# A change to a kernel

A Trainium2 kernel in raw Bass. Each change is traced through the code before it is run; then its result is given, and at the end why.

## The inputs

From the reference program:

~~~python
D_MODEL = 1024
BATCH = 1
SEQ = 512
DEPTH = 2
GRID_W = 64
CTX_LEN = 256
N_MIXERS = 2
HEAD_DIM = 64
N_Q_HEADS = D_MODEL // HEAD_DIM
N_KV_HEADS = N_Q_HEADS // 4
GQA_GROUP = N_Q_HEADS // N_KV_HEADS
Q_DIM = N_Q_HEADS * HEAD_DIM
KV_DIM = N_KV_HEADS * HEAD_DIM
WINDOW = 128
ATTN_BLOCK = 128
ROPE_THETA = 10000.0
ROPE_AXIS_DIM = HEAD_DIM // 2
CONV_WIDTH = 3
D_FF_DENSE = 2816
N_EXPERTS = 8
TOP_K = 2
D_FF_EXPERT = 3584
MOE_BLOCK = 128
LN_EPS = 1e-5
MASK_VALUE = -1e30
DEEPNORM_ALPHA = (2 * DEPTH) ** 0.25
DEEPNORM_BETA = (8 * DEPTH) ** -0.25
N_ATTN_LAYERS = (DEPTH + N_MIXERS - 1) // N_MIXERS
N_CONV_LAYERS = DEPTH // N_MIXERS
N_DENSE_LAYERS = (DEPTH + 1) // 2
N_MOE_LAYERS = DEPTH // 2
kernel_name = 'hybrid_window_gqa_shortconv_moe_dit'
_drawn_inputs = setup_inputs
def setup_inputs(seed: int = 0) -> dict:
    key = jax.random.key(seed)
    ks = jax.random.split(key, 22)
    D = D_MODEL
    def nrm(k, shape, scale):
        return jax.random.normal(k, shape, jnp.float32) * scale
    return {
        'x': nrm(ks[0], (BATCH, SEQ, D), 1.0),
        'c': nrm(ks[1], (BATCH, D), 1.0),
        'ctx': nrm(ks[2], (BATCH, CTX_LEN, D), 1.0),
        'c_ctx': nrm(ks[3], (D,), 1.0),
        'w_mod': nrm(ks[4], (DEPTH, D, 6 * D), 0.5 * D ** -0.5),
        'b_mod': nrm(ks[5], (DEPTH, 6 * D), 0.01),
        'ln_g': 1.0 + nrm(ks[6], (DEPTH, 2, D), 0.02),
        'ln_b': nrm(ks[7], (DEPTH, 2, D), 0.02),
        'attn_w_qkv': nrm(ks[8], (N_ATTN_LAYERS, D, Q_DIM + 2 * KV_DIM), D ** -0.5),
        'attn_w_o': nrm(ks[9], (N_ATTN_LAYERS, Q_DIM, D), Q_DIM ** -0.5 * DEEPNORM_BETA),
        'attn_sink': nrm(ks[10], (N_ATTN_LAYERS, N_Q_HEADS), 0.5),
        'conv_w_in': nrm(ks[11], (N_CONV_LAYERS, D, 3 * D), D ** -0.5),
        'conv_w': nrm(ks[12], (N_CONV_LAYERS, CONV_WIDTH, D), CONV_WIDTH ** -0.5),
        'conv_w_out': nrm(ks[13], (N_CONV_LAYERS, D, D), D ** -0.5 * DEEPNORM_BETA),
        'ffn_w1': nrm(ks[14], (N_DENSE_LAYERS, D, D_FF_DENSE), D ** -0.5),
        'ffn_w3': nrm(ks[15], (N_DENSE_LAYERS, D, D_FF_DENSE), D ** -0.5),
        'ffn_w2': nrm(ks[16], (N_DENSE_LAYERS, D_FF_DENSE, D), D_FF_DENSE ** -0.5 * DEEPNORM_BETA),
        'moe_router': nrm(ks[17], (N_MOE_LAYERS, D, N_EXPERTS), D ** -0.5),
        'moe_w1': nrm(ks[18], (N_MOE_LAYERS, N_EXPERTS, D, D_FF_EXPERT), D ** -0.5),
        'moe_w3': nrm(ks[19], (N_MOE_LAYERS, N_EXPERTS, D, D_FF_EXPERT), D ** -0.5),
        'moe_w2': nrm(ks[20], (N_MOE_LAYERS, N_EXPERTS, D_FF_EXPERT, D), D_FF_EXPERT ** -0.5 * DEEPNORM_BETA),
    }
def setup_inputs(seed=0):
    import zlib
    import numpy as np
    out = dict(_drawn_inputs(seed))
    spreads = {}
    factors = {'ctx': 6.689, 'c_ctx': 3.238, 'b_mod': 6.411, 'attn_sink': 64.0}
    for name, (base, spread) in spreads.items():
        noise = np.random.default_rng([zlib.crc32(name.encode()), seed]).standard_normal(out[name].shape)
        drawn = base * np.exp(spread * noise) if base else spread * noise
        out[name] = __import__('jax').numpy.asarray(drawn.astype(out[name].dtype))
    for name, factor in factors.items():
        out[name] = (out[name] * factor).astype(out[name].dtype)
    return out
~~~

## The kernel

This version passes the check below. Parts that the changes do not touch are left out, as marked.

~~~python
from contextlib import ExitStack, contextmanager
import concourse.bass as bass
from concourse import mybir
F32 = mybir.dt.float32
F32R = mybir.dt.float32r
I32 = mybir.dt.int32
U32 = mybir.dt.uint32
ALU = mybir.AluOpType
ACT = mybir.ActivationFunctionType
AX = mybir.AxisListType
P = 128
D = 1024
# ... lines 13 to 15 left out
HD = 64
# ... lines 17 to 19 left out
NE = 8
# ... lines 21 to 67 left out
RC = {"ones": (0, 128), "upper": (128, 256), "iota": (256, 264), "base": (264, 272)}
N_RC = 272
class Turns:
# ... lines 71 to 75 left out
        for i, per in self.levels:
# ... lines 77 to 85 left out
    def counted(self, i, per):
        before = dict(self.at)
# ... lines 88 to 95 left out
    def loop(self, eng, count, per, start=0):
        before = dict(self.at)
# ... lines 98 to 107 left out
def program(nc, small, xT_in, ctxT_in, rope, maskin, rconst, lnrow, w_mod, w_pre, w_moe, out):
    with ExitStack() as ctx:
# ... lines 110 to 192 left out
        HT = put("ht", [P, 4, D], F32, o_al)
        XTH = put("xth", [P, KD, CAP], F32R, o_xz)
        XTL = put("xtl", [P, KD, CAP], F32R, o_xz + 8192)
        XR = put("xr", [P, 4, D], F32, r2)
# ... lines 197 to 208 left out
        RT = put("rt", [P, N_RC], F32, r2 + 45088)
# ... lines 210 to 227 left out
        MM = put("mm", [P, 4, NE], F32, o + 1760)
# ... lines 229 to 262 left out
        PS = ctx.enter_context(nc.psum_tensor("ps", [P, 8, 512], F32))
        xg_d = nc.dram_tensor("dispatched_x", [N_ROWS, D], F32).ap()
# ... lines 265 to 294 left out
        mask_ready, pos_full, gate_in, gate_exp = map(sem, ("choice_ready", "pos_full", "gate_in", "gate_exp"))
        wra_ready, wsum_ready, spread_full, ht_ready, xr_ready = map(sem, (
            "router_scaled", "router_sums", "affine_rows_full", "ht_ready", "xr_ready"))
        tr_full, tr_free = sem("rows_full"), sem("rows_free")
        dest_ready, routed, back_ready = sem("dest_ready"), sem("routed"), sem("gather_rows_ready")
        piece_read = [sem(f"piece_read_{n}") for n in ("up_first", "up_second", "down_first", "down_second")]
        zero_ready, zeroed, scattered = sem("zero_ready"), sem("zeroed"), sem("scattered")
# ... lines 302 to 322 left out
        ones = RT[:, 0:P]
        upper = RT[:, P:2 * P]
# ... lines 325 to 488 left out
        def attention_pe(pe, second_done):
            pe.wait_ge(rope_done, 8)
            pe.wait_ge(kv_ready, 3)
            def scores(s):
# ... lines 493 to 496 left out
                def part(f, c, n, keys):
                    rows_ = slice(HD * f, HD * f + HD)
                    at = score_at(s, f, c)
                    return pe.matmul(PSF[:, at:at + BLK * n], Q[rows_, j, b * BLK:(b + 1) * BLK], keys[rows_],
                                     start=True, stop=True, skip_group_check=True)
# ... lines 502 to 515 left out
            def row_sums(t):
                pe.wait_ge(rs_ready, t + 1)
                for q in range(2):
                    for f in range(2):
                        h = batch_cols(t).start + 2 * q + f
                        ins = pe.matmul(PSF[HD * f:HD * f + HD, ROWS_AT + q * BLK:ROWS_AT + (q + 1) * BLK],
                                        RS[:, h:h + 1].to_broadcast([P, HD]), ident, start=True, stop=True,
                                        skip_group_check=True, tile_position=(0, HD * f))
# ... lines 524 to 531 left out
            def values(p, chunks):
                b, kp, n = p // 8, p % 8 // 4, n_keys(p)
                for c in chunks:
                    for f in range(2):
# ... lines 536 to 538 left out
                        ins = pe.matmul(PS[HD * f:HD * f + HD, 7, (p % 2) * BLK:(p % 2 + 1) * BLK], v,
                                        PTS[p % 2][:, n * f + c, :], start=(c == 0), stop=(c == n - 1),
                                        skip_group_check=True, tile_position=(0, HD * f))
# ... lines 542 to 660 left out
        def _(pool):
# ... lines 662 to 700 left out
            for i in range(4):
                pool.wait_ge(ht_ready, i + 1)
                for c in range(2):
                    pool.indirect_dma_start(xg_d[:, :], bass.IndirectOffsetOnAxis(ap=DI[:, c, i:i + 1], axis=0),
                                            HT[:, i, :], None).then_inc(scattered, 16)
# ... lines 706 to 741 left out
        def _(act):
# ... lines 743 to 941 left out
            for i in range(4):
                act.wait_ge(tr_full, i + 1)
                act.activation(XR[:, i, :].rearrange("p (b n) -> p b n", b=2), PS[:, 2 + 2 * (i % 2):4 + 2 * (i % 2), :],
                               ACT.Identity, bias=SHIFTS[:, i:i + 1], scale=RSTD[:, i:i + 1]).then_inc(tr_free, 1)
# ... lines 946 to 1033 left out
        def _(dve):
# ... lines 1035 to 1357 left out
                    if name == "dn2":
                        coefs(2, 1, 1, 0, 1)
                    if name == "co":
                        coefs(3, 2, 1, 3, 4)
                        router_weights()
                    gate = modcol(layer, 2 if name in ("o", "co") else 5)
                    lastpart = name in NORMS
                    tiles = DOWN6 if name == "dn1" else [[2 * j, 2 * j + 1] for j in range(4)]
                    dve.wait_ge(mod_free, mf[0])
                    if name in ("dn0", "co"):
                        dve.wait_ge(xz_ready, 2 * KD if name == "dn0" else 4 * KD)
                    for j, h in enumerate(svs):
                        if j + 1 < ns or not lastpart:
                            nx = svs[(j + 1) % ns]
                            split(nx, nx)
                        if name in ("o", "dn2") and j + 2 == ns:
                            split(1, 1)
                        if lastpart and j + 1 == ns:
                            if name == "co":
                                low_part(0)
                                low_part(1)
                            else:
                                last_unit(NORMS[name], gate)
                                mf[0] += 1
                                continue
                            dve.wait_ge(half_done, 1)
                        else:
                            done(h)
                        for k in tiles[j]:
                            bank = k % 4
                            if lastpart and k == KD - 1:
                                done(h)
                            ins = residual(k, PS[:, bank, :], gate)
                            if lastpart:
                                nz[0] += 1
                                ins.then_inc(z_ready, 1)
                                dve.wait_ge(z_ready, nz[0])
                                if k % 2:
                                    dve.sem_inc(pair_free[bank // 2], 1)
                                if k < KD - 2:
                                    sums(k, NORMS[name])
                                else:
                                    ns_[0] += 1
                            else:
                                step(ins)
                                if k % 2:
                                    dve.sem_inc(pair_free[bank // 2], 1)
                        if name == "co" and j == 0:
                            mod_batch(N_MODB - 1)
                    if name == "co":
                        last_norm()
            def by_token(a):
                return a.rearrange("p (b o) -> p b o", o=1).to_broadcast([P, NBLK, NE])
            def by_expert(a):
                return a.rearrange("p (o e) -> p o e", o=1).to_broadcast([P, NBLK, NE])
            dve.wait_ge(shift_ready, 5)
            dve.tensor_tensor(LG[:], zl[:, :, 0:NE], by_token(RSTD[:]), ALU.mult)
            step(dve.tensor_tensor(PB[:], by_expert(CSB[:, 0:NE]), by_token(SHIFTS[:]), ALU.mult))
            step(dve.tensor_tensor(PB[:], PB[:], by_expert(CSB[:, NE:2 * NE]), ALU.add))
            step(dve.tensor_tensor(LG[:], LG[:], PB[:], ALU.add))
            for i in range(4):
                ins = dve.max(MX[:, i, :], LG[:, i, :])
            step(ins)
            for i in range(4):
                ins = dve.max_index(IX[:, i, :], MX[:, i, :], LG[:, i, :])
            step(ins)
            step(dve.tensor_copy(IXF[:], IX[:, :, 0:2]))
            dve.wait_ge(rc_in, 16)
            for c in range(2):
                ins = dve.tensor_tensor(OH[:, c], by_expert(RT[:, 256:264]), IXF[:, :, c:c + 1].to_broadcast([P, NBLK, NE]),
                                        ALU.is_equal)
            step(ins)
            dve.tensor_copy(RI[:, 0:1], RT[:, 256 + NO_KIND:257 + NO_KIND])
            dve.tensor_tensor(MM[:], OH[:, 0], OH[:, 1], ALU.add).then_inc(mask_ready, 1)
            dve.tensor_tensor(DD[:, 0, :], MX[:, :, 1], MX[:, :, 0], ALU.subtract).then_inc(gate_in, 1)
            def affine_tile(dst, i, first, second):
                src = XR[:, i, :].rearrange("p (b n) -> p b n", b=2)
                d = dst[:, i, :].rearrange("p (b n) -> p b n", b=2)
                step(dve.tensor_tensor(d, src, PS[:, first:first + 2, :], ALU.mult))
                return dve.tensor_tensor(d, d, PS[:, second:second + 2, :], ALU.add)
# ... lines 1438 to 1445 stand in the diff
            step(dve.tensor_tensor_scan(OV[:, 1, :], RT[:, 0:8], OV[:, 0, :], 0.0, ALU.mult, ALU.add))
            step(dve.tensor_scalar(ADJ[:], OV[:, 1, :], float(CAP), float((NE - 2) * CAP), ALU.mult, ALU.add))
            dve.tensor_scalar(PT1[:].rearrange("p t e -> p (t e)"), PS[:, 2, 0:32], float(CAP), None, ALU.is_ge)
            dve.tensor_scalar(INP[:].rearrange("p t e -> p (t e)"), PS[:, 2, 0:32], float(P), None, ALU.is_ge)
            step(dve.tensor_tensor(ADJ[:], ADJ[:], RT[:, 264:272], ALU.subtract))
            dve.tensor_tensor(PB[:], PS[:, 2, 0:4 * NE].rearrange("p (b e) -> p b e", b=NBLK), by_expert(RT[:, 264:272]),
                              ALU.add)
            step(dve.tensor_tensor(PT1[:], PT1[:], by_expert(ADJ[:]), ALU.mult))
            step(dve.tensor_tensor(PB[:], PB[:], PT1[:], ALU.add))
            for c in range(2):
                ins = dve.tensor_tensor(OP[:, c], OH[:, c], PB[:], ALU.mult)
# ... lines 1457 to 1462 stand in the diff
            for x in range(MAX_OVER):
                step(dve.tensor_scalar(OV[:, 2, :], OV[:, 1, :], float(x), None, ALU.is_le))
                step(dve.tensor_reduce(RF[:, 8 + x:9 + x], OV[:, 2, :], AX.X, ALU.add))
            counts = RF[:, 0:8]
            iota = RT[:, 256:264]
            dve.tensor_scalar(PIECED[:], counts, float(P), None, ALU.is_gt)
            dve.tensor_scalar(BEFORE[:], counts, float(P + PIECE), None, ALU.is_gt)
            step(dve.tensor_scalar(PIECE_ADD[:], iota, float(PIECE_AREA - CAP), float(PIECE_ROWS - P), ALU.mult, ALU.add))
            step(dve.scalar_tensor_tensor(out=PIECE_ADD[:], in0=BEFORE[:], scalar=float(PIECE), in1=PIECE_ADD[:],
                                          op0=ALU.mult, op1=ALU.add))
            step(dve.tensor_tensor(BEFORE[:], BEFORE[:], PIECED[:], ALU.add))
            step(dve.scalar_tensor_tensor(out=PIECED[:], in0=counts, scalar=float(P + PIECE_MAX), in1=PIECED[:],
                                          op0=ALU.is_le, op1=ALU.mult))
            step(dve.scalar_tensor_tensor(out=counts, in0=counts, scalar=float(P + PIECE_MAX), in1=BEFORE[:],
                                          op0=ALU.is_gt, op1=ALU.add))
            dve.tensor_copy(RI[:, 1:13], RF[:, 0:12])
            step(dve.tensor_tensor_scan(BEFORE[:], RT[:, 0:8], PIECED[:], 0.0, ALU.mult, ALU.add))
            dve.tensor_tensor(TTF[:], PIECED[:].rearrange("p (e o) -> p e o", o=1).to_broadcast([P, NE, GROUPS]),
                              iota[:, 0:GROUPS].rearrange("p (o g) -> p o g", o=1).to_broadcast([P, NE, GROUPS]), ALU.mult)
            step(dve.tensor_tensor(BEFORE[:], BEFORE[:], PIECED[:], ALU.subtract))
            step(dve.tensor_scalar(BEFORE[:], BEFORE[:], float(GROUPS), 1.0, ALU.mult, ALU.add))
            step(dve.tensor_tensor(TT[:].rearrange("p (e g) -> p e g", e=NE), TTF[:],
                                   BEFORE[:].rearrange("p (e o) -> p e o", o=1).to_broadcast([P, NE, GROUPS]), ALU.add))
            step(dve.memset(BEFORE[:], 0.0))
            dve.sem_inc(routed, 1)
            step(dve.tensor_tensor(PIECE_ADD[:], PIECE_ADD[:], PIECED[:], ALU.mult))
            step(dve.tensor_tensor(INP[:], INP[:], by_expert(PIECE_ADD[:]), ALU.mult))
            step(dve.tensor_tensor(PB[:], PB[:], INP[:], ALU.add))
            for c in range(2):
                ins = dve.tensor_tensor(OP[:, c], OH[:, c], PB[:], ALU.mult)
            step(ins)
            step(dve.tensor_reduce(DF[:], OP[:], AX.X, ALU.add))
            step(dve.tensor_copy(BACK[:], DF[:]))
            dve.wait_ge(gate_exp, 1)
            step(dve.tensor_scalar(DD[:, 2, :], DD[:, 1, :], 1.0, None, ALU.add))
            step(dve.reciprocal(GA[:, 0, :], DD[:, 2, :]))
            dve.tensor_tensor(GA[:, 1, :], DD[:, 1, :], GA[:, 0, :], ALU.mult).then_inc(back_ready, 1)
            def gated(q):
                dve.wait_ge(se_ready, t.n("se"))
                dve.tensor_tensor(HE[:], SE[:], up_view(q, 1), ALU.mult).then_inc(he_ready, 1)
            def hidden(q):
                dve.wait_ge(hh_ready, t.n("hh"))
                dve.tensor_tensor(HL[:].rearrange("p a n -> p (a n)"), PS[:, 2 * q, :],
                                  HH[:].rearrange("p a n -> p (a n)").bitcast(F32), ALU.subtract).then_inc(hl_ready, 1)
            def token_tiles(i):
                q = XT_ORDER[i]
                dve.wait_ge(xth_ready, t.n("xth"))
                dve.tensor_tensor(XTL[:, 2 * q:2 * q + 2, :].rearrange("p k n -> p (k n)"), PS[:, q, :],
                                  XTH[:, 2 * q:2 * q + 2, :].rearrange("p k n -> p (k n)").bitcast(F32),
                                  ALU.subtract).then_inc(xtl_ready, 1)
            def result(r):
                dve.wait_ge(y_full, r)
                dve.wait_ge(ys_free, r)
                dve.tensor_copy(YS[:, 1, :].rearrange("p (b n) -> p b n", b=2), PS[:, 6:8, :]).then_inc(ys_b, 1)
            def group(upto=None):
                gated(0)
                low_part(4)
                hidden(0)
                low_part(0)
                low_part(1)
                gated(1)
                low_part(5)
                hidden(1)
                if upto is not None:
                    for i in range(3):
                        token_tiles(i)
                low_part(2)
                if upto is not None:
                    token_tiles(3)
                    result(upto)
                low_part(3)
            def last_group(r):
                gated(0)
                low_part(4)
                hidden(0)
                gated(1)
                low_part(5)
                hidden(1)
                result(r)
            turn = {("hs", h): 1 for _, h in WHERE.values()}
# ... lines 1543 to 1571 left out
            dve.wait_ge(spread_full, 4)
            for i in range(4):
                ins = affine_tile(XR, i, 0, 2)
# ... lines 1575 to 1581 left out
            def mixed(i):
# ... lines 1583 to 1586 left out
                dve.tensor_tensor(ZF[i][:], ZF[i][:], XR[:, i, :], ALU.add).then_inc(zf_ready, 1)
# ... lines 1588 to 1613 left out
        def _(pe):
            t = Turns()
            def three(outp, wh, wl, ah, al, first, last):
                pe.matmul(outp, wh, ah, start=first, stop=False, skip_group_check=True)
                pe.matmul(outp, wh, al, start=False, stop=False, skip_group_check=True)
                return pe.matmul(outp, wl, ah, start=False, stop=last, skip_group_check=True)
# ... lines 1620 to 1657 left out
            def mod_unit(r, outs):
                pe.wait_ge(raw_loaded[r], t.n(("raw", r)) * 16)
                for k in range(KD):
                    j = 32 * (k % 4)
                    ins = pe.matmul(outs[j:j + 32, :], SILP[:, k, :], raw8(r)[:, k, :], start=(k < 4), stop=(k >= 4),
                                    skip_group_check=True, tile_position=(0, j))
# ... lines 1664 to 1666 left out
            for p in range(MOD_A // 2 + 1):
# ... lines 1668 to 1672 left out
                if p >= 1:
                    pe.wait_ge(mrow_ready, p)
                    for c in range(4):
                        at = 2 * (4 * (p - 1) + c)
                        ins = pe.matmul(PS[:, 7, at:at + 2], MP[p - 1][:, c * P:(c + 1) * P], SEL[:], start=True,
                                        stop=True, skip_group_check=True)
# ... lines 1679 to 1685 left out
            def mod_cols(e):
# ... lines 1687 to 1689 left out
                for c in range(4):
                    at = 4 * e + c
                    ins = pe.matmul(PS[:, 7, at:at + 1], MP[e][:, c * P:(c + 1) * P], SEL[:, 0:1], start=True, stop=True,
                                    skip_group_check=True)
                if e == MOD_E // 2 - 1:
                    ins.then_inc(mod_full, 1)
            def half_stats(stage, h):
# ... lines 1697 to 1700 left out
                for col, src in ((0, ZS), (1, QS)):
                    for b in range(2):
                        at = 4 * h + 2 * col + b
                        ins = pe.matmul(PS[:, 7, at:at + 1], src[:, (2 * h + b) * BLK:(2 * h + b + 1) * BLK], mean_w[:, 0:1],
                                        start=True, stop=True, skip_group_check=True)
                ins.then_inc(stats_full, 1)
            def half_rows(stage, h):
                pe.wait_ge(shift_ready, 2 * (stage - 1) + h + 1)
                for part, src in enumerate((RSTD, SHIFTS)):
                    for b in range(2):
                        at = HALF * part + b * BLK
                        ins = pe.matmul(PS[:, 6 - h, at:at + BLK], src[:, 2 * h + b:2 * h + b + 1].to_broadcast([P, P]), ident,
                                        start=True, stop=True, skip_group_check=True)
# ... lines 1714 to 1730 left out
            def row_logits(k):
# ... lines 1732 to 1734 left out
                for b in range(NBLK):
                    pe.matmul(PS[:, 7, (NE + 1) * b:(NE + 1) * (b + 1)], XZ[:, k, b * BLK:(b + 1) * BLK], WRA[:, k, :],
                              start=(k == 0 and b == 0), stop=(k == KD - 1), skip_group_check=True)
            def last_stats():
                def squares(src, last):
                    for b in range(NBLK):
                        at = (NE + 1) * NBLK + b
                        ins = pe.matmul(PS[:, 7, at:at + 1], src[:, b * BLK:(b + 1) * BLK], mean_w[:, 0:1],
                                        start=False, stop=last, skip_group_check=True)
# ... lines 1744 to 1752 left out
            def mod_batch(n):
                pe.wait_ge(mod_sums, (n + 1) * MOD_B)
                pe.wait_ge(mod_free, t.n("mod"))
                if n == N_MODB - 1:
                    pe.wait_ge(rc_in, 16)
                    pe.wait_ge(wsum_ready, 1)
                    pe.matmul(PS[:, 7, 2 * NE:4 * NE], ones, WSUM[:], start=True, stop=True, skip_group_check=True)
                for c in range(2 * MOD_B):
                    at = (n % 2) * MOD_B + c // 2
                    ins = pe.matmul(PS[:, 7, c:c + 1], MSB[:, at, (c % 2) * P:(c % 2 + 1) * P], mean_w[:, 0:1],
                                    start=True, stop=True, skip_group_check=True)
# ... lines 1764 to 1830 left out
                        for r, h, j in pos[2:]:
                            up_unit(r, h, j)
                    else:
                        rper.update({("pair", 0): ns // 2, ("pair", 1): ns // 2})
                        with t.loop(pe, count, rper) as i:
                            for r, h, j in pos:
                                up_unit(r, h, j)
                    fl_n += count * ns
                elif name == "dn1":
                    pe.wait_ge(fl_ready, fl_n - 1)
                    nk = FF_PARTS[1]
                    for r, h, j in pos:
                        ready(r, h)
                        hi = HI[h][:].rearrange("p (a n) -> p a n", n=P)
                        lo = LO[h][:].rearrange("p (a n) -> p a n", n=P)
                        for a in range(16):
                            d, k = divmod(16 * j + a, nk)
                            if k == 0 and d % 2 == 0:
                                pair((d // 2) % 2)
                            if (d, k) == (0, nk - 1):
                                pe.wait_ge(fl_ready, fl_n)
                            ins = three(PS[:, d % 4, :], hi[:, a, :], lo[:, a, :], FH[:, k, :], FL[:, k, :],
                                        k == 0, k == nk - 1)
                        ins.then_inc(unit_done[h], 1)
                elif name == "conv":
                    rper.update({("pair", 0): 1, ("pair", 1): 1, ("pair", 2): 1})
                    for r, h, j in pos[:2]:
                        ready(r, h)
                        pair(j)
                    units_by_half(svs[:2], wide, 2)
                    ready(2, 2)
                    pair(2)
                    unit_k(2, [PS[:, 4, :], PS[:, 5, :]])
                    with t.loop(pe, count - 1, rper, 1) as i:
                        for r, h, j in pos:
                            ready(r, h)
                            pair(j)
                            unit_k(h, [PS[:, 2 * j, :], PS[:, 2 * j + 1, :]])
                    fl_n += count
                else:
                    a_, l_ = (AH, AL) if name == "o" else (FH, FL)
                    if name == "o":
                        pe.wait_ge(ol_ready, 4 * NBLK)
                    else:
                        pe.wait_ge(fl_ready, fl_n - 1)
                    newest = KD - 2 if name == "co" else KD - 1
                    for r, h, j in pos:
                        ready(r, h)
                        pair(j % 2)
                        if name in ("o", "dn2") and j + 1 == ns:
                            unit_by_half(h, NORMS[name], a_, l_)
                            continue
                        unit_k(h, [PS[:, 2 * (j % 2), :], PS[:, 2 * (j % 2) + 1, :]], a_, l_,
                               last=(newest, fl_n) if j == 0 and name != "o" else None,
                               half=name == "co" and j + 1 == ns,
                               between=(4, 5) if name == "co" and j + 1 == ns else ())
                        if name == "co" and j in (1, 2):
                            row_logits(2 * j - 2)
                            row_logits(2 * j - 1)
                        if name == "co" and j == 0:
                            mod_batch(N_MODB - 1)
                if name == "co":
                    last_stats()
            def rows(i):
                if i < 2:
                    pair(1 + i)
                else:
                    pe.wait_ge(tr_free, i - 1)
                if i == 2:
                    pe.wait_ge(dest_ready, 1)
                for k in range(KD):
                    ins = pe.transpose(PS[:, 2 + 2 * (i % 2) + k // 4, (k % 4) * P:(k % 4 + 1) * P],
                                       XZ[:, k, i * P:(i + 1) * P], ident)
                ins.then_inc(tr_full, 1)
            def spread(bank, which):
                for k in range(KD):
                    ins = pe.matmul(PS[:, bank + k // 4, (k % 4) * P:(k % 4 + 1) * P],
                                    COEF[:, 3, which, k:k + 1].to_broadcast([P, P]), ident, start=True, stop=True,
                                    skip_group_check=True)
                ins.then_inc(spread_full, 1)
# ... lines 1911 to 1928 stand in the diff
                r, _ = WHERE[j]
                pe.wait_ge(raw_used[r], t.n(("raw", r)) + 1)
            def token_tiles(i):
                q = XT_ORDER[i]
                for k in (2 * q, 2 * q + 1):
                    for s in range(2):
                        ins = pe.transpose(PS[:, q, (k % 2) * CAP + s * P:(k % 2) * CAP + (s + 1) * P],
                                           XG[:, s, k * P:(k + 1) * P], ident)
                ins.then_inc(xt_full, 1)
            def piece_up(q, m):
                outs = PS[:, 2 * q + 1, :].rearrange("p (a n) -> p a n", a=2)
                wide = 2 * m
                for k in range(KD):
                    for j in range(P // m):
                        ins = pe.matmul(outs[m * j:m * (j + 1), :, 0:wide], XTF[:, k, 0:m],
                                        RAWU[q][:, :, k, wide * j:wide * (j + 1)], start=(k == 0), stop=(k == KD - 1),
                                        skip_group_check=True, tile_position=(0, m * j))
                ins.then_inc(piece_read[q], 1)
            def up_part(q, tiles, s, i, k, first, last):
                hi, lo = ((HIA, LOA), (HIB, LOB))[q]
                cols_ = slice(s * P, (s + 1) * P)
                return three(PS[:, 2 * q + s, :], XTH[:, k, cols_], XTL[:, k, cols_], hi[:, :, k, :], lo[:, :, k, :],
                             first, last)
            def with_piece(kind, part):
                if kind is not None:
                    with pe.If(kind > 0):
                        with pe.If(kind < 2):
                            part(PIECE)
                        with pe.If(kind > 1):
                            part(PIECE_MAX)
            def up_first(tiles, r, kind):
                for j in (0, 1):
                    arrived(j)
                ks = [k for i in XT_ORDER for k in (2 * i, 2 * i + 1)]
                for s in range(tiles):
                    for i, k in enumerate(ks):
                        if s == 0 and i % 2 == 0:
                            pe.wait_ge(xtl_ready, r * 4 - (3 - i // 2))
                        if i == KD - 1:
                            with_piece(kind, lambda m: piece_up(0, m))
                        ins = up_part(0, tiles, s, i, k, i == 0, i == KD - 1)
                ins.then_inc(up_done[0], 1)
            def up_second(tiles, g, kind):
                for j in (2, 3):
                    arrived(j)
                with_piece(kind, lambda m: piece_up(1, m))
                for s in range(tiles):
                    for k in range(KD):
                        ins = up_part(1, tiles, s, k, k, k == 0, k == KD - 1)
                        if (s, k) == (0, 2):
                            with pe.If(g < 1):
                                t.skip("he", -1)
                                turn_hidden(0, tiles, kind)
                ins.then_inc(up_done[1], 1)
            def turn_piece(q, m):
                turned_ = PS[:, 2 * q, :].rearrange("p (k n) -> p k n", k=2)
                if m == PIECE:
                    for h in range(2):
                        pe.matmul(turned_[64 * h:64 * h + 64, :, P:P + m], HE[:, 1, 0:64],
                                  ident.rearrange("p (k h n) -> p k h n", k=2, h=2)[:, :, h, :], start=True, stop=True,
                                  skip_group_check=True, tile_position=(0, 64 * h))
                else:
                    pe.transpose(turned_[:, :, P:P + m], HE[:, 1, 0:P], ident)
            def turn_hidden(q, tiles, kind):
                pe.wait_ge(he_ready, t.n("he"))
                with_piece(kind, lambda m: turn_piece(q, m))
                for k in range(2):
                    for s in range(tiles):
                        ins = pe.transpose(PS[:, 2 * q, k * CAP + s * P:k * CAP + (s + 1) * P],
                                           HE[:, s, k * P:(k + 1) * P], ident)
                ins.then_inc(ht_full, 1)
            def piece_down(q, m):
                w = RAW[WHERE[4 + q][0]][:].rearrange("p (k n) -> p k n", k=2)
                wide = 8 * m
                for k in range(2):
                    for c in range(P // m):
                        ins = pe.matmul(PS[m * c:m * (c + 1), 6, 0:wide], HF[:, k, 0:m], w[:, k, wide * c:wide * (c + 1)],
                                        start=False, stop=True, skip_group_check=True, tile_position=(0, m * c))
                ins.then_inc(piece_read[2 + q], 1)
            def down(q, tiles, kind):
# ... lines 2009 to 2022 left out
            def expert(tiles, r, more, kind=None):
# ... lines 2024 to 2026 left out
                with t.loop(pe, GROUPS, turn) as g:
# ... lines 2028 to 2032 left out
                    with pe.If(g < 1):
                        pe.wait_ge(ys_a, r)
                        pe.wait_ge(ys_b, r)
                        for b in range(4):
                            pe.matmul(PS[:, 4 + b, 0:1], ident, BEFORE[:, 0:1], start=True, stop=True, skip_group_check=True)
# ... lines 2038 to 2051 left out
            def by_count(e):
                kind = pe.value_load(RI[0:1, bass.ds(e, 1)], min_val=0, max_val=NO_KIND)
                with pe.If(kind == 3):
                    n = pe.snap(finished, min_val=0, max_val=NE - 1)
                    with t.counted(n, turn_e):
                        expert(2, n + 1, e < NE)
                    pe.reg_add(finished, finished, 1)
                with pe.If(kind < 3):
                    n = pe.snap(finished, min_val=0, max_val=NE - 1)
                    with t.counted(n, turn_e):
                        expert(1, n + 1, e < NE, kind)
                    pe.reg_add(finished, finished, 1)
            with pe.Fori(0, NE + 1) as e:
                by_count(e)
                with pe.If(e < 1):
                    pe.wait_ge(tr_free, 4)
# ... lines 2068 to 2084 left out
            for k in range(KD):
                ins = pe.matmul(PS[:, 4 + k // 4, (k % 4) * P:(k % 4 + 1) * P], mean_w, DG[:, k, :], start=True, stop=True,
                                skip_group_check=True)
            ins.then_inc(g2_full, 1)
            for i in range(4):
# ... lines 2090 to 2094 left out
                for b in range(2):
                    for c in range(2):
                        ins = pe.matmul(PS[:, (2 * i + 6) % 8 + b, :], DGA[:, 2 * i + c, :],
                                        YG[i][c][:, 512 * b:512 * b + 512], start=(c == 0), stop=(c == 1),
                                        skip_group_check=True)
# ... lines 2100 to 2108 left out
    order = [8 * kp + 4 * h + g for kp in range(2) for g in range(4) for h in range(2)]
# ... lines 2110 to 2187 left out
~~~

## The check

Each version is built for the chip and then run in the instruction-level simulator with its race detector on. The run must end, and the outputs must be finite and agree with the reference within bounds. A version can fail by a data race, a semaphore race, a deadlock, NaN or inf, wrong values, a read of memory that it has not written, or a refusal by the build. The simulator fills memory that was never written with NaN and refuses most reads of bytes that still belong to an earlier tile.

## Change 1, to the kernel above

~~~diff
--- before.py
+++ after.py
@@ -1438,8 +1438,10 @@
             def row_tile(i):
                 dve.wait_ge(tr_free, i + 1)
                 affine_tile(HT, i, 0, 6).then_inc(ht_ready, 1)
-            dve.wait_ge(spread_full, 2)
-            row_tile(0)
+            first_row = HT[:, 0, :].rearrange("p (b n) -> p b n", b=2)
+            dve.wait_ge(tr_free, 1)
+            dve.wait_ge(spread_full, 1)
+            dve.tensor_tensor(first_row, XR[:, 0, :].rearrange("p (b n) -> p b n", b=2), PS[:, 0:2, :], ALU.mult)
             dve.wait_ge(pos_full, 1)
             step(dve.tensor_copy(RF[:, 0:8], PS[:, 2, 32:40]))
             step(dve.tensor_scalar(OV[:, 0, :], RF[:, 0:8], float(CAP), None, ALU.is_gt))
@@ -1457,6 +1459,8 @@
             step(ins)
             step(dve.tensor_reduce(DF[:], OP[:], AX.X, ALU.add))
             dve.tensor_copy(DI[:], DF[:]).then_inc(dest_ready, 1)
+            dve.wait_ge(spread_full, 2)
+            dve.tensor_tensor(first_row, first_row, PS[:, 6:8, :], ALU.add).then_inc(ht_ready, 1)
             for i in range(1, 4):
                 row_tile(i)
             step(dve.tensor_copy(RF[:, 11:12], OV[:, 1, 7:8]))
@@ -1911,18 +1915,18 @@
             rows(0)
             pair(0)
             spread(0, 0)
+            pe.wait_ge(tr_free, 1)
+            pe.wait_ge(mask_ready, 1)
+            counted = PS[:, 2, 0:40].rearrange("p (t e) -> p t e", e=NE)
+            pe.matmul(counted[:, 1:5, :], ones, MM[:], start=True, stop=False, skip_group_check=True)
+            pe.matmul(counted[:, 0:1, :], upper, MM[:, 0:1, :], start=True, stop=True, skip_group_check=True)
+            pe.matmul(counted[:, 1:4, :], upper, MM[:, 1:4, :], start=False, stop=False, skip_group_check=True)
+            for j in range(3, 0, -1):
+                ins = pe.matmul(counted[:, 5 - j:5, :], ones, MM[:, 0:j, :], start=False, stop=(j == 1),
+                                skip_group_check=True)
+            ins.then_inc(pos_full, 1)
             pe.wait_ge(shift_ready, 5)
             spread(6, 1)
-            pe.wait_ge(tr_free, 1)
-            pe.wait_ge(mask_ready, 1)
-            for i in range(4):
-                for j in range(i + 1):
-                    pe.matmul(PS[:, 2, 8 * i:8 * i + 8], ones if j < i else upper, MM[:, j, :], start=(j == 0),
-                              stop=(j == i), skip_group_check=True)
-            for j in range(4):
-                ins = pe.matmul(PS[:, 2, 32:40], ones, MM[:, j, :], start=(j == 0), stop=(j == 3),
-                                skip_group_check=True)
-            ins.then_inc(pos_full, 1)
             for i in range(1, 4):
                 rows(i)
             def arrived(j):
~~~

### Trace

1. The diff, in order.
 - DVE: `row_tile(0)` is split. The product of `XR[:, 0, :]` with banks 0 and 1 goes to `first_row` (`HT[:, 0, :]`) after `tr_free` 1 and `spread_full` 1.
 - DVE: the sum with banks 6 and 7 comes after `dest_ready`, behind `spread_full` 2, and increments `ht_ready`.
 - PE: the counting matmuls move before `pe.wait_ge(shift_ready, 5)` and `spread(6, 1)`. They become six wide matmuls over `counted`, bank 2 columns 0:40 seen as [P, 5, 8].

2. Is the early write of `HT[:, 0, :]` ordered after its inputs? ACT writes `XR[:, i, :]` with `.then_inc(tr_free, 1)`, so `tr_free` 1 covers tile 0. `spread(0, 0)` writes banks 0 and 1, and its last matmul increments `spread_full` to 1. The Trainium skill's TensorE page states that matmuls complete in program order, so this value also covers all earlier PE reads of whatever shares the storage of HT. The declarations of the other aliases of `o_al` are left out. The inputs are closed by the two waits.

3. Is the second half ordered after the first? The multiply carries no increment, and the sum reads `first_row` in place. Between them stand `step(dve.tensor_copy(RF[:, 0:8], PS[:, 2, 32:40]))` and a long row of further stepped DVE instructions. The body of `step` is left out, but the same idiom separates dependent instructions throughout. The DVE queue is strict FIFO, so if `step` makes DVE wait on the increment of its own instruction, that wait also covers the earlier multiply. The race is not indicated. `affine_tile` for i = 1, 2, 3 is unchanged in its waits.

4. Do the `ht_ready` counts still match? Pool waits for 1, 2, 3, 4. The sum gives the first increment, and `row_tile(1)` to `row_tile(3)` give the other three. Pool's scatter for i = 0 also uses DI, which is written before the sum on DVE; DVE is FIFO and `dest_ready` is attached to that copy. The order of increments matches.

5. Can the moved waits deadlock? PE now runs `rows(0)`, `spread(0, 0)`, waits `tr_free` 1, waits `mask_ready` 1, counts, increments `pos_full`, waits `shift_ready` 5, and runs `spread(6, 1)`. DVE waits `shift_ready` 5 before LG and increments `mask_ready` after MM, neither of which needs `pos_full` or `spread_full` 2. It then waits `tr_free` 1, `spread_full` 1 and `pos_full` 1, all of which PE and ACT can supply. `spread_full` 2 needs only PE. `rows(2)` waits for `dest_ready`, which DVE gives before it waits for `spread_full` 2. No cycle appears.

6. Are the banks free of collisions? The counts write bank 2 after ACT has read banks 2 and 3 (`tr_free` 1). While DVE multiplies from banks 0 and 1, PE writes bank 2, then banks 6 and 7, then banks 4 and 5 in `rows(1)`. `rows(2)` reuses bank 2 only after `dest_ready`. DVE reads of bank 2 finish before that increment. Banks 6 and 7 are read after `spread_full` 2. These are disjoint.

7. Are the wide operands legal? `counted[:, 1:5, :]` is 32 fp32 columns beside MM as [P, 4, 8]; `counted[:, 0:1, :]` pairs with `MM[:, 0:1, :]`; `counted[:, 5 - j:5, :]` pairs with `MM[:, 0:j, :]`, which gives 2:5 with 0:3, 3:5 with 0:2, 4:5 with 0:1. Shapes agree, each output is inside one bank, and the partitions step through dim 0.

8. What arithmetic is intended? Write M0..M3 for the masks of the four blocks, O for `ones` and U for `upper`. The old code leaves t=0: U·M0; t=1: O·M0+U·M1; t=2: O·M0+O·M1+U·M2; t=3: O·M0+O·M1+O·M2+U·M3; t=4: O times all four. The new terms, if all added, give exactly that: the first matmul supplies O·M0, O·M1, O·M2, O·M3 at t=1..4, the third supplies U·M1..U·M3, and the loop supplies the rest.

9. Do they all add? The skill's PSUM page states that a matmul with `first_mm` clears the written bits over the whole 2 KiB bank for the quadrants it writes, whichever bytes it covers, and leaves the data. Trip by trip:
 - First matmul, `start=True`: columns 8:40 hold O·M0, O·M1, O·M2, O·M3, with bits set there.
 - Second matmul, `start=True`: it writes columns 0:8 with U·M0, and clears the bits of columns 8:40.
 - Third matmul, `start=False`: the bits of columns 8:32 are clear, so U·M1, U·M2, U·M3 overwrite. O·M0, O·M1, O·M2 are lost. Bits are set on 8:32.
 - j=3, columns 16:40: t=2 becomes U·M2+O·M0; t=3 becomes U·M3+O·M1; t=4 has a clear bit, so O·M2 overwrites O·M3.
 - j=2, columns 24:40: t=3 adds O·M0; t=4 becomes O·M2+O·M1.
 - j=1, columns 32:40: t=4 becomes O·M2+O·M1+O·M0.

10. Did the old code meet the same clear? Each of its groups ran all its adds before the next `start=True`, and finished data survives a clear. `row_logits`, which does interleave groups in bank 7, uses `start=(k == 0 and b == 0)` only. The new order leaves four column groups open across the second start. `skip_group_check=True` keeps any group check from being expected to stop it.

11. What follows in the numbers? t=1 lacks O·M0, so tokens of block 1 get ranks beginning again at 0 for each expert and collide with block 0 tokens. t=2 lacks O·M1, t=3 lacks O·M2, and the expert totals `PS[:, 2, 32:40]` lack block 3. With 512 tokens and two choices each, there are 1024 choices, and block 1 alone has 256 of them, so collisions are certain with this data. Several tokens scatter to one row of `xg_d`, one of them lands, and the others gather an expert result for a wrong token. The routed part of the output is wrong for a large fraction of tokens.

12. Can another failure come first? Ranks and totals are smaller sums of the same nonnegative terms, so the scatter does not obviously leave its range. A rank in block 3 may exceed the reduced total, and then a gathered result row may be one no expert wrote; the lines that write result rows are left out, so NaN or an unwritten read is possible but depends on the data. Duplicate rows between scatter DMAs might also be reported as a race, though the passing code already leaves these scatters unordered.

13. Weighed up: synchronisation and operand legality hold, while the second `start=True` in bank 2 discards open partial sums on every schedule. The forecast is finite but wrong values, with an unwritten result row or NaN as the lesser possibility.

Verdict before the run: it gives wrong values (chance of passing: 3 in 100).

### Result

The version failed with a data race.

~~~text
RaceCondition: Single-core race (core 0)
WRITE(dispatched_x) without proper synchronization with prior op WRITE(dispatched_x) that updates scattered to 16, but this WRITE only waited on scattered >= 0. Both are SDMA packets (numbered per (queue, engine) ring, over the whole run, in the order their producers registered them): prior is packet #57 on SWDGE queue 0 (qPoolDynamic) engine 6; current is packet #59 on SWDGE queue 0 (qPoolDynamic) engine 0: different SDMA engines of one queue, and nothing but a waited semaphore orders packets across engines. Remedy: wait the earlier DMA's semaphore before issuing the later one, or keep every  [cut]
Prior Instruction I-1130 :  PL DMACopy out=[dt.float32@dispatched_x_set:[[1024, 2816], [1, 1024]]] in=[dt.float32@ht_116_set:[[4096, 128], [1, 1024]], dt.uint32@di_173_set:[[8, 128], [1, 1]], R[Pool_last_index_1128]] queue=qPoolDynamic mode=Copy oob_is_err=True cce_op=AluOpType.bypass single_packet=False ant_dge_precooked=False  update:S[scattered]+=16
Current Instruction I-1137 :  PL DMACopy out=[dt.float32@dispatched_x_set:[[1024, 2816], [1, 1024]]] in=[dt.float32@ht_116_set+1024:[[4096, 128], [1, 1024]], dt.uint32@di_173_set+1:[[8, 128], [1, 1]], R[Pool_last_index_1135]] queue=qPoolDynamic mode=Copy oob_is_err=True cce_op=AluOpType.bypass single_packet=False ant_dge_precooked=False  update:S[scattered]+=16
~~~

## Trying a fix

Step 9 found the fault; step 12 allowed for its appearing as a race. I-1130 scatters block 0 (`HT` offset 0, `DI` offset 0), I-1137 block 1 (offsets 1024 and 1): repeated ranks meet in `dispatched_x`. Both starts in bank 2 must precede every open sum. The message's remedy is cut.

~~~diff
--- before.py
+++ after.py
@@ -1919,6 +1919,6 @@
             pe.wait_ge(mask_ready, 1)
             counted = PS[:, 2, 0:40].rearrange("p (t e) -> p t e", e=NE)
+            pe.matmul(counted[:, 0:1, :], upper, MM[:, 0:1, :], start=True, stop=True, skip_group_check=True)
             pe.matmul(counted[:, 1:5, :], ones, MM[:], start=True, stop=False, skip_group_check=True)
-            pe.matmul(counted[:, 0:1, :], upper, MM[:, 0:1, :], start=True, stop=True, skip_group_check=True)
             pe.matmul(counted[:, 1:4, :], upper, MM[:, 1:4, :], start=False, stop=False, skip_group_check=True)
             for j in range(3, 0, -1):
~~~

Columns 0:8 are finished before the wide start clears bank 2's bits, and their data stays. Columns 8:40 then keep their bits through every add, so ranks and all five sums match the old code and scattered rows become distinct. The patch adds no wait or increment. A fault later than the second scatter could have been hidden, but the waits of the change trace soundly, so a pass is expected. Chance of passing: 93 in 100.

The patched version passed the check.

The passed run confirms that swapping the two matmuls removes the reported race and that the values agree within bounds; it was not run on a chip. The patch cures the fault, adds no wait and keeps the whole change. "The message's remedy is cut" holds for its end only: the first half, a wait on the earlier DMA's semaphore, is printed. Such a wait would order the scatters but leave the sums wrong. "Both starts in bank 2 must precede every open sum" is too strict: the wide start opens the sums itself, and it is enough that no start falls while another sum is open.

## Why change 1 failed

The Trainium skill's PSUM page decides the case: a start clears the written bits of the whole 2 KiB bank in the quadrants written, and leaves the data. Before the change each count group finished before the next start, and the distinct rows that followed protected the unordered scatters. A chip is harmed too: the sums are lost without an error, and by the DMA page nothing orders the writes across engines.

The trace in hindsight. Steps 8 to 11 found the cause. Step 12 went wrong on how it shows first. It set the report aside with "though the passing code already leaves these scatters unordered". That assumed the missing wait was harmless in itself, without asking what made it so.

The loop in the Pool block prints `pool.wait_ge(ht_ready, i + 1)` and two `indirect_dma_start` calls into `xg_d`, with no wait on `scattered` between them. Only distinct entries of `DI` keep those writes apart. Step 11 had just shown that the entries repeat, so the race follows before any output is compared.

Step 13 therefore ranked wrong values first and dropped the race from its weighing. Its claim that synchronisation holds is false as well, since the scatters were safe only while their rows were distinct. The unwritten result row or NaN in step 12 was shown by no run of the failing version; the patched version restores the full totals that this suspicion rested on.

To carry over. When matmuls of several accumulation groups that share a PSUM bank and a 32-partition quadrant are reordered or merged, check that no `start=True` falls while another group there is still adding. If the sums become scatter rows, ask whether unordered DMAs relied on those rows being distinct.
